# A change to a kernel

A Trainium2 kernel in raw Bass. Each change is traced through the code before it is run; then its result is given, and at the end why.

## The inputs

From the reference program:

~~~python
D_MODEL = 1024
BATCH = 1
SEQ = 256
DEPTH = 1
DEC_BATCH = 8
DEC_SEQ = 4
PAST_LEN = 2048
PAGE_SIZE = 128
D_MIX = D_MODEL
SSD_WIDTH = D_MIX // 2
SSD_HEAD_DIM = 64
SSD_HEADS = SSD_WIDTH // SSD_HEAD_DIM
SSD_GROUPS = 2
HEADS_PER_GROUP = SSD_HEADS // SSD_GROUPS
D_STATE = 128
CONV_W = 4
CONV_DIM = SSD_WIDTH + 2 * SSD_GROUPS * D_STATE
SSD_CHUNK = 128
MLP_WIDTH = D_MIX - SSD_WIDTH
MLP_HEADS = 8
MLP_HEAD_DIM = MLP_WIDTH // MLP_HEADS
MLP_CHUNK = 128
IN_DIM = SSD_WIDTH + CONV_DIM + SSD_HEADS + 2 * MLP_WIDTH
N_EXPERTS = 32
TOP_K = 4
D_FF = D_MODEL
SWIGLU_LIMIT = 7.0
SWIGLU_ALPHA = 1.702
MOE_BLOCK = 128
PLE_DIM = 256
EPS = 1e-6
kernel_name = "hymba_ssd_chunkmlp_moe_step"
~~~

## The kernel

This version passes the check below. Parts that the changes do not touch are left out, as marked.

~~~python
from contextlib import ExitStack
import concourse.bass as bass
from concourse import mybir
ALU = mybir.AluOpType
ACT = mybir.ActivationFunctionType
AX_X = mybir.AxisListType.X
F32 = mybir.dt.float32
BF16 = mybir.dt.bfloat16
I32 = mybir.dt.int32
P = 128
D = 1024
KD = D // P
T_PROMPT, B_S, L_S = 256, 8, 4
# ... lines 14 to 17 left out
NCH = 3
# ... lines 19 to 23 left out
NE, TOPK, FF = 32, 4, 1024
PLE = 256
CAP = 64
PASSES = -(-T // CAP)
NCOL = PASSES * NE + 2
# ... lines 29 to 31 left out
def plan_psum():
# ... lines 33 to 60 left out
    place, full, free, turn = {}, [0] * 8, [0] * 8, {}
    for name, reads, bank in jobs:
# ... lines 63 to 73 left out
def build(nc, I, O):
    PS = plan_psum()
    ctx = ExitStack()
    with ctx:
        def sb(name, shape, dt=F32):
            return ctx.enter_context(nc.sbuf_tensor(name, shape, dt))
        def semaphores(text):
            return {n: ctx.enter_context(nc.semaphore(n)) for n in text.split()}
        ring = sb("ring", [P, 12 * 2048])
# ... lines 83 to 161 left out
        chosen = upper[0:96, 0:CAP].bitcast(BF16).rearrange("p (x s) -> p x s", x=2)
        b_up3 = view(3584, 1024).bitcast(BF16)[0:96]
        b_down3 = view(20988, 512).bitcast(BF16)[0:96]
        rem = view(4608, NCH, D)
        sg, sl, sq = view(4608, 512), view(5120, 512), view(5632, 512)
        act_h = view(6144, 512)
        actT = view(6656, 4, 2, CAP)
        gsel = view(7168, NCH, P)
        aT_flat = aT[:, :, :].rearrange("p k t -> p (k t)")
        xT = aT_flat[:, 0:1024].rearrange("p (x k s) -> p x k s", x=2, k=KD)
        ysb = aT_flat[:, 1024:2048]
        sel = aT_flat[:, 2048:2240].bitcast(BF16).rearrange("p (x c s) -> p x c s", x=2, c=NCH)
        pos_t, gate_t = view(15872, NCH, NCOL), view(16358, NCH, NCOL)
        lgt, mrep, _, gat, ex, prk = (view(16844 + 120 * n, NCH, 40) for n in range(6))
# ... lines 176 to 182 left out
        ones_b = upper[:, CAP:2 * CAP].bitcast(BF16)
# ... lines 184 to 186 left out
        mask_b = small[:, :, :].rearrange("p a b -> p (a b)")[:, CAP:CAP + 48].bitcast(BF16).rearrange("p (c e) -> p c e", c=NCH)
# ... lines 188 to 190 left out
        yout = view(13312, NCH, D)
        w_xbc = ring[:, 0:8192].rearrange("p (k n) -> p k n", k=KD)
        w_zuv = [ring[:, 8192 + 4096 * n:12288 + 4096 * n].rearrange("p (k n) -> p k n", k=KD) for n in range(3)]
        w_zuv3 = ring[:, 8192:20480].rearrange("p (t k n) -> p t k n", t=3, k=KD)
        w_o = ring[:, 0:8192].rearrange("p (k n) -> p k n", k=KD)
        w_dt = ring[:, 20480:20544].rearrange("p (k n) -> p k n", k=KD)
# ... lines 197 to 202 stand in the diff
            return (BODY * N_TILES // N_BUFS) * q + (N_TILES * x + j) // N_BUFS + 1
# ... lines 204 to 211 stand in the diff
        bank_full = [ctx.enter_context(nc.semaphore(f"bank_full{b}")) for b in range(8)]
        bank_free = [ctx.enter_context(nc.semaphore(f"bank_free{b}")) for b in range(8)]
# ... lines 214 to 220 stand in the diff
            "gm_in pre_ok root_ok counted xact_ok xdtd_ok xt_full xt_ready y_full y_ok y_out ygs yn_ok yo_ok ysb_ok z_in")
        piece_in = [ctx.enter_context(nc.semaphore(f"piece_in{q}")) for q in range(5)]
        LAST_U2, LAST_U3, LAST_D0, LAST_D1, LAST_D2 = piece_in
        x_in = [ctx.enter_context(nc.semaphore(f"x_in{c}")) for c in range(NCH)]
        pw_in = [ctx.enter_context(nc.semaphore(f"pw_in{q}")) for q in range(2)]
        w_full = [ctx.enter_context(nc.semaphore(f"w_full{s}")) for s in range(N_BUFS)]
# ... lines 227 to 232 left out
        def filled(eng, name):
            b, full, _, _ = PS[name]
            eng.wait_ge(bank_full[b], full)
            return bank[b]
        def stored(eng, name):
            b, _, _, after = PS[name]
# ... lines 239 to 241 left out
        def freed(name):
            return bank_free[PS[name][0]]
        PP, PP_BANK = [(2, None), (0, 0), (1, 0), (0, 1), (1, 1)], [3, 5, 6, 7, 4]
        PAIRS = BODY * MID // 2
        BANK_END = PS["end_moe"]
        LAST_BANK = [5, 6, 0, 1, 3]
        XT0_BANKS = (2, 5)
        SPLIT = 384
# ... lines 250 to 255 left out
        def over(ap, shape):
            return ap.unsqueeze(2).to_broadcast(shape)
        block = ctx.enter_context(nc.Block())
        @block.sync
        def _(sp):
# ... lines 261 to 263 left out
            sp.dma_start(h[0:T_S, 2, :], I["x_sample"].rearrange("b s d -> (b s) d")).then_inc(x_in[2], 16)
# ... lines 265 to 271 left out
            sp.dma_start(wsp, I["w_spatial"][0].rearrange("h i j -> i h j")).then_inc(S["wsp_in"], 16)
            sp.dma_start(bsn[0:MHEADS, :], I["b_spatial"][0]).then_inc(S["bs_in"], 16)
            sp.dma_start(brow[:, :], I["b_router"][0].partition_broadcast(P)).then_inc(S["brow_in"], 16)
# ... lines 275 to 277 left out
            sp.dma_start(bup_f[:, 512:768], I["b_down"][0].rearrange("e (q n) -> (e q) n", n=256)).then_inc(S["bup_in"], 16)
            sp.dma_start(w_zuv[1], w_in[:, :, o + HEADS:o + HEADS + MLP]).then_inc(S["u_in"], 16)
            sp.dma_start(w_zuv[2], w_in[:, :, o + HEADS + MLP:o + HEADS + 2 * MLP]).then_inc(S["v_in"], 16)
            sp.dma_start(vgb[:, 0, :], I["v_norm_g"][0].partition_broadcast(P)).then_inc(S["vgb_in"], 16)
            sp.dma_start(vgb[:, 1, :], I["v_norm_b"][0].partition_broadcast(P)).then_inc(S["vgb_in"], 16)
            sp.dma_start(wrt[:, :, :], I["w_router"][0].rearrange("(k p) n -> p k n", p=P)).then_inc(S["wrt_in"], 16)
            sp.wait_ge(S["bup_stored"], 96)
            b, full, _, _ = PS["dt"]
            sp.wait_ge(bank_full[b], full)
            sp.dma_start(h0, I["state_ssm"][0].rearrange("b h q n -> b (h q) n").rearrange("b (t p) n -> p b t n", p=P))\
              .then_inc(S["h0_in"], 16)
            b, full, _, _ = PS[("xbc", 7)]
            sp.wait_ge(bank_full[b], full)
            sp.dma_start(w_o, I["w_out"][0].rearrange("(k p) n -> p k n", p=P)).then_inc(S["wo_in"], 16)
            def up_rows(ap, j, first):
                if first:
                    return ap[256 * j:256 * j + 256, :].rearrange("(p a) n -> p (a n)", a=2)
                rows = ap[512 * (j // 2):512 * (j // 2) + 512, :].rearrange("(p a) n -> p a n", a=4)
                return rows[:, 2 * (j % 2):2 * (j % 2) + 2, :].rearrange("p a n -> p (a n)")
            def up_pair(ap, j):
                return ap[256 * j:256 * j + 512, :].rearrange("(p a) n -> p (a n)", a=4)
            def down_rows(ap, j):
                rows = ap.rearrange("(p b) n -> p b n", b=8)
                return rows[:, 4 * j:4 * j + 4, :].rearrange("p b n -> p (b n)")
            def down_pair(ap):
                return ap.rearrange("(p b) n -> p (b n)", b=8)
            def fetch_tile(e, x, j):
                w = I["w_up"][0] if j < UP_TILES else I["w_down"][0]
                w = w[e] if isinstance(e, int) else w[bass.ds(e, 1)].rearrange("e r n -> (e r) n")
                src = up_rows(w, j, isinstance(e, int) and e == 0) if j < UP_TILES else down_rows(w, j - UP_TILES)
                sp.dma_start(tile_of(x, j), src).then_inc(w_full[buf(x, j)], 16)
            def fetch_pair(e, x, j):
                w = I["w_up"][0] if j < UP_TILES else I["w_down"][0]
                w = w[e] if isinstance(e, int) else w[bass.ds(e, 1)].rearrange("e r n -> (e r) n")
                src = up_pair(w, j) if j < UP_TILES else down_pair(w)
                sp.dma_start(tile_of(x, j, 2), src).then_inc(w_full[buf(x, j)], 16)
                sp.sem_inc(w_full[buf(x, j + 1)], 16)
            for j, job in ((2, "zuv2"), (4, ("v", 1)), (5, None), (3, ("u", 1))):
                if job:
                    b, full, _, _ = PS[job]
# ... lines 318 to 324 stand in the diff
            fetch_tile(1, 1, 0)
            fetch_tile(1, 1, 1)
            sp.wait_ge(S["wo_half"], 1)
            fetch_tile(0, 0, 0)
            sp.wait_ge(S["mix_done"], 1)
            parts = bup_split.rearrange("t e n -> (t e) n")
            sp.dma_start(b_up3, parts[:, 0:2 * FF]).then_inc(S["bias_in"], 16)
            sp.dma_start(b_down3, parts[:, 2 * FF:]).then_inc(S["bias_in"], 16)
# ... lines 333 to 347 stand in the diff
            def fetch_wide(i, e, x, js=(0, 2, 4), single=()):
                for j in js:
                    if j in single:
                        fetch(i, e, x, (j, j + 1))
                    elif j == 0:
# ... lines 353 to 372 stand in the diff
            for x in range(BODY):
                fetch_wide(BODY * (last - 1) + x, BODY * (last - 1) + x, x, single=(2,) if x == 3 else ())
            sp.wait_ge(S["npass_ok"], 2)
            n_pass = sp.value_load(npi[0:1, 0:1], min_val=1, max_val=PASSES)
            n_more = sp.value_load(npi[0:1, 1:2], min_val=0, max_val=PASSES - 1)
            with sp.If(n_pass > 1):
                with sp.Fori(0, n_more) as r:
                    for x in range(BODY):
                        fetch_wide(r * NE + BODY * last + x, BODY * last + x, x)
                    with sp.Fori(0, last) as q:
                        for x in range(BODY):
                            fetch_wide(r * NE + NE + BODY * q + x, BODY * q + x, x)
            for x in range(BODY):
# ... lines 386 to 400 stand in the diff
            sp.wait_ge(S["up_full"], n_more * (2 * NE) + 2 * NE - 2)
            src, dst = down_rows(I["w_down"][0][NE - 1], 1), tile_of(3, 5)
            sp.dma_start(dst[:, 0:2048], src[:, 0:2048]).then_inc(w_full[buf(3, 5)], 16)
            sp.dma_start(dst[:, 2048:3072], src[:, 2048:3072]).then_inc(LAST_D1, 16)
            sp.dma_start(dst[:, 3072:4096], src[:, 3072:4096]).then_inc(LAST_D2, 16)
            sp.wait_ge(S["up_full"], n_pass * (2 * NE))
            wpg = I["w_ple_gate"][0].rearrange("(k p) n -> p k n", p=P)
# ... lines 408 to 410 left out
            sp.dma_start(gfin, I["norm_final_g"].partition_broadcast(P)).then_inc(S["gf_in"], 16)
            ypr = O["y_prompt"].rearrange("a (c p) d -> p (a c) d", p=P)
            for n, c in enumerate(ORDER):
                for hf in ((1,) if c == 1 else (0, 1)):
                    half = slice(SPLIT, D) if c == 1 else slice(512 * hf, 512 * hf + 512)
                    sp.wait_ge(S["yo_ok"], 5 if c == 1 else 2 * n + hf + 1)
                    if c < 2:
                        sp.dma_start(ypr[:, c, half], yout[:, c, half]).then_inc(S["y_out"], 16)
                    else:
                        sp.dma_start(O["y_sample"].rearrange("b s d -> (b s) d")[:, half], yout[0:T_S, 2, half])\
# ... lines 421 to 423 left out
        def _(pool):
# ... lines 425 to 430 left out
            pool.affine_select(out=ident[:, :], in_=ident[:, :], compare_op=ALU.not_equal, fill=1.0,
                               base=0, pattern=[[-1, P]], channel_multiplier=1).then_inc(S["ident_ok"], 1)
# ... lines 433 to 470 left out
            with nc.allow_non_contiguous_dma(reason="pairs of gains"):
                pool.dma_start(gmoe2[:, :].rearrange("p (j a) -> p j a", a=2),
                               I["norm_moe_g"][0].rearrange("(j p a) -> p j a", p=P, a=2)).then_inc(S["gm_in"], 16)
                pool.dma_start(gmoe[:, :].rearrange("p (j a) -> p j a", a=4),
                               I["norm_moe_g"][0].rearrange("(j p a) -> p j a", p=P, a=4)).then_inc(S["gm_in"], 16)
# ... lines 476 to 491 left out
            for t in range(1, L_S):
                at = 2 * T_S - B_S + B_S * t
                pool.dma_start(O["new_conv_sample"][0, :, t - 1, :], cv[at:at + B_S, :]).then_inc(S["cv_out"], 16)
# ... lines 495 to 500 left out
            pool.dma_start(O["new_ssm_prompt"][0, 0].rearrange("h q n -> (h q) n").rearrange("(t p) n -> p t n", p=P),
                           xdt[:, 0, :].rearrange("p (t n) -> p t n", t=4)).then_inc(S["hf_out"], 16)
# ... lines 503 to 507 left out
            pool.dma_start(w_pp, I["w_ple_proj"][0].rearrange("(k p) n -> p k n", p=P)).then_inc(S["pr_in"], 16)
            pool.dma_start(prows[:, 0:2, :], I["p_prompt"][0].rearrange("a (c p) d -> p (a c) d", p=P))\
                .then_inc(S["pr_in"], 16)
            pool.dma_start(prows[0:T_S, 2, :], I["p_sample"][0].rearrange("b s d -> (b s) d")).then_inc(S["pr_in"], 16)
# ... lines 512 to 515 left out
            for t in range(3):
                r = slice(NE * t, NE * t + NE)
                pool.tensor_copy(one_hot[r, 0:PASSES * NE].rearrange("p (n e) -> p n e", n=PASSES),
                                 ident[r, r].unsqueeze(1).to_broadcast([NE, PASSES, NE])).then_inc(S["oh_tab"], 1)
                pool.wait_ge(S["oh_tab"], t + 1)
            pool.memset(ones_b, 1.0).then_inc(S["tables"], 1)
            pool.tensor_copy(strict_b, strict[:, :]).then_inc(S["tables"], 1)
            pool.memset(lgt, BIG).then_inc(S["tables"], 1)
            for table, value in ((top4, BIG), (gat, 0.0), (prk, 0.0), (pos_t, -1.0), (gate_t, 0.0)):
                pool.memset(table, value).then_inc(S["tables"], 1)
            def row_rstd(n):
# ... lines 527 to 529 left out
                pool.wait_ge(S["hss"], n + 1)
# ... lines 531 to 533 left out
                for k in range(3):
                    step(pool.tensor_scalar(t, out, v, out, ALU.mult, ALU.mult))
                    last = pool.tensor_scalar(out, t, 1.5, out, ALU.add, ALU.mult)
                    if k == 2:
                        last.then_inc(S["rso_ok"], 1)
                    else:
# ... lines 540 to 546 stand in the diff
            pool.wait_ge(S["ns_out"], 16)
            pool.wait_ge(S["v_out"], 16)
            pool.wait_ge(S["hf_out"], 16)
            pool.wait_ge(S["ns_out"], 16)
        @block.tensor
        def _(pe):
            def open_bank(name):
                b, _, before, _ = PS[name]
                if before:
                    pe.wait_ge(bank_free[b], before)
                return bank[b]
            def close_bank(name, mm):
                mm.then_inc(bank_full[PS[name][0]], 1)
            def keep_clock(n, b, rows):
                for _ in range(n):
                    pe.matmul(bank[b][:, :], rows[:, 0:P], rows[:, 0:P].unsqueeze(1).to_broadcast([P, 4, P]),
                              start=True, stop=True)
            pe.wait_ge(S["idle_ok"], 1)
            keep_clock(8, 7, idle_rows)
            pe.wait_ge(S["ident_ok"], 1)
            pe.wait_ge(S["g_in"], 16)
            o = open_bank("gx")
            close_bank("gx", pe.transpose(o[:, 0:KD], grow[0:KD, :], ident[0:KD, 0:KD]))
            def transposed(name, src, c, k0=0):
                o = open_bank(name)
                for j in range(4):
                    k = k0 + j
                    mm = pe.transpose(o[:, j * ROWS[c]:(j + 1) * ROWS[c]], src[0:ROWS[c], c, k * P:(k + 1) * P],
                                      ident[0:ROWS[c], 0:ROWS[c]])
                close_bank(name, mm)
            def rows_product(tag, c, w, ks=range(KD), first=True, last=True, src=aT, halves=(0, 1), split=False):
                for hf in ((None,) if c == 2 else halves):
                    name = (tag, 2) if c == 2 else (tag, c, hf)
                    o = open_bank(name) if first else bank[PS[name][0]]
                    sums = 2 if split and c == 2 else 1
                    for k in ks:
                        start, stop = first and k - ks[0] < sums, last and ks[-1] - k < sums
                        for f in ((0, 1) if c == 2 else (hf,)):
                            at = T_S * (2 * (k % sums) + f)
# ... lines 586 to 621 left out
            pe.wait_ge(S["rdiag_ok"], NCH)
# ... lines 623 to 628 left out
            for k in range(KD):
                at = T_S * (k % 4)
# ... lines 631 to 728 left out
            pe.wait_ge(S["h0_in"], 16)
# ... lines 730 to 735 left out
            def decode_rows(b):
                stored(pe, ("h0T", b))
                stored(pe, ("h0T", b + 1))
                for n in range(2):
                    for g in range(GROUPS):
                        at = T_S * (2 * n + g)
                        mm = pe.matmul(yos[at:at + T_S, 0:256], cmask[:, g, b + n, :],
                                       h0t[:, (b + n) % 4, 256 * g:256 * g + 256], start=(b == 0), stop=(b == B_S - 2))
                if b < B_S - 2:
                    mm.then_inc(S["h0t_used"], 1)
# ... lines 746 to 842 left out
            def turned_logits(c, ks=range(KD)):
                o = open_bank(("lgT", c)) if ks[0] == 0 else bank[PS[("lgT", c)][0]]
                for k in ks:
                    if k % 4 == 0:
                        stored(pe, ("mT", c, k // 4))
                    at = T_S * (k % 4)
# ... lines 849 to 880 left out
            pe.wait_ge(S["tables"], 2)
# ... lines 882 to 893 left out
            def pass_columns(d):
                at = CAP * (d % 4)
# ... lines 896 to 899 left out
            def chunk_0(ds):
                for d in ds:
                    cols, out = pass_columns(d)
# ... lines 903 to 906 left out
            pe.wait_ge(S["m3_ok"], 1)
            keep_clock(2, 7, parts_0)
            pe.wait_ge(S["sel0_ok"], 4)
            for d in range(KD):
                cols, out = pass_columns(d)
                pe.matmul(out, mbs[0:96, cols], sel[0:96, 0, 2, :], start=(d == 4), stop=False)
# ... lines 913 to 924 left out
            for d in range(KD):
                cols, out = pass_columns(d)
                mm = pe.matmul(out, h[:, 1, cols], sel_rs[:, 1, :], start=False, stop=(d % 4 == 3))
# ... lines 928 to 931 left out
            def gather(x):
                for d in range(KD):
                    cols = slice(4 * P * (d // 4) + d % 4, 4 * P * (d // 4 + 1), 4)
                    out = bank[2][:, CAP * d:CAP * d + CAP]
                    pe.matmul(out, mbs[0:96, cols], sel[0:96, x, 2, :], start=True, stop=False)
                    for c in range(2):
                        for t in range(3):
                            mm = pe.matmul(out, mbf[:, c, t, cols], sel[:, x, c, :], start=False,
                                           stop=(c == 1 and t == 2))
                mm.then_inc(S["xt_full"], 1)
            pe.sem_inc(S["y_full"], 1)
# ... lines 943 to 950 stand in the diff
                    before = scatter_reads(j - 2) if j >= 2 else 0
                    pe.wait_ge(s_free[j % 2], S_READS[j % 2] * m + before + S_BASE)
                    o = bank[5 + j % 2]
                    for f in ((hf,) if c < 2 else (0, 1)):
                        mm = pe.matmul(o[:, :] if c < 2 else o[T_S * f:T_S * f + T_S, :], gselT[:, TOK[c]],
                                       ysb[:, 512 * f:512 * f + 512], start=True, stop=True)
                    mm.then_inc(s_full[j % 2], 1)
            def turn_selection(i, m):
                pe.wait_ge(S["g_ok"], i + 1)
                pe.wait_ge(S["a1_free"], 3 * m + 2)
                for c in range(NCH):
                    mm = pe.transpose(bank[7][:, TOK[c]], gsel[0:ROWS[c], c, :], ident[0:ROWS[c], 0:ROWS[c]])
                mm.then_inc(S["a1_full"], 1)
            def expert(q, x, add_before, first=False, after_pp=False, final=False):
                i, m, odd = BODY * q + x, 2 * q + x // 2, x % 2
                if not first:
                    up_bias(i, odd)
                pe.wait_ge(S["xt_ready"], 1 if first else i + 2)
                for j in range(UP_TILES):
# ... lines 970 to 983 stand in the diff
                    if j < 3:
                        mm.then_inc(S["w_used"], 1)
                    if first and j == 0:
                        for n, c in enumerate(ORDER):
                            mm = pe.matmul(bank[6][0:1, 0:NE], ones_b[0:ROWS[c], 0:1], mask_b[0:ROWS[c], c, :],
# ... lines 989 to 996 left out
                    if final and j == 2:
                        turn_selection(i, m)
                if not final:
                    pe.wait_ge(S["sel_ok"], i + 2)
                    if first:
                        pe.wait_ge(S["m3_ok"], 3)
                    gather(1 - odd)
                    if odd:
                        turn_selection(i, m)
                def turn_act(n):
                    if n == 0:
                        pe.wait_ge(S["a0_free"], i + 1)
                    else:
                        pe.wait_ge(S["a1_free"], 3 * m + 2 * odd + 1)
# ... lines 1011 to 1016 left out
                if not final:
                    turn_act(1)
                pe.wait_ge(S["ysb_ok"], 2 * i + 1)
                for hf in range(2):
                    pe.matmul(bank[4][CAP * hf:CAP * hf + CAP, :], chosen[:, odd, :],
                              b_down3[:, 512 * hf:512 * hf + 512], start=True, stop=False)
                pe.wait_ge(S["a0_free"], i + 2)
                for k in range(8):
                    t, b = divmod(k, 4)
                    if b == 0:
                        pe.wait_ge(w_full[buf(x, UP_TILES + t)], landed(q, x, UP_TILES + t))
                    if final and k == 1:
                        turn_act(1)
                    if final and k in (2, 6, 7):
                        pe.wait_ge({2: LAST_D0, 6: LAST_D1, 7: LAST_D2}[k], 32)
                    if k == 2:
# ... lines 1033 to 1043 stand in the diff
            with pe.Fori(1, MID) as q:
                for x in range(BODY):
                    expert(q, x, x % 2 == 0)
            pe.wait_ge(S["pr_in"], 48)
            pe.wait_ge(S["up_free"], 2 * BODY * MID + 1)
            for k in range(2):
# ... lines 1050 to 1072 left out
            for x in range(BODY):
                expert(n_more * (NE // BODY) + (NE // BODY - 1), x, x % 2 == 0, final=(x == BODY - 1))
# ... lines 1075 to 1104 left out
        def _(act):
# ... lines 1106 to 1110 left out
            act.dma_start(grow[0:KD, :], I["norm_mix_g"][0].rearrange("(k p) -> k p", p=P)).then_inc(S["g_in"], 16)
            def squares(scratch, src, sums, sem, n):
                if n:
                    act.wait_ge(S[sem], n)
                act.activation(scratch, src, ACT.Square, accum_out=sums).then_inc(S[sem], 1)
            act.wait_ge(S["vinit"], 1)
            step(act.activation(junk_x[:, 0:1], ss_x[:, 0:1], ACT.Square))
            for c in range(NCH):
                r = slice(0, ROWS[c])
                act.wait_ge(x_in[c], 16)
                if c == 2:
                    act.dma_start(prow[0:24, :], I["state_conv"][0].rearrange("b k n -> (b k) n")).then_inc(S["par_in"], 16)
                    act.dma_start(prow[24:28, :], I["conv_w"][0]).then_inc(S["par_in"], 16)
                    act.dma_start(prow[28:29, :], I["conv_b"]).then_inc(S["par_in"], 16)
                    act.dma_start(prow[29:30, 0:SSD], I["ssd_norm_g"]).then_inc(S["par_in"], 16)
                    act.dma_start(prow[29:30, SSD:D], I["mlp_out_g"]).then_inc(S["par_in"], 16)
                    act.dma_start(prow[30:31, :], I["norm_moe_g"]).then_inc(S["par_in"], 16)
                    act.dma_start(prow[31:32, :], I["norm_ple_g"]).then_inc(S["par_in"], 16)
                    act.dma_start(pbrow[:, 0:HEADS], I["dt_bias"]).then_inc(S["par_in"], 16)
                    act.dma_start(pbrow[:, HEADS:2 * HEADS], I["a_log"]).then_inc(S["par_in"], 16)
                    act.dma_start(pbrow[:, 2 * HEADS:], I["d_skip"]).then_inc(S["par_in"], 16)
# ... lines 1132 to 1137 left out
            act.wait_ge(freed("par"), PS["par"][2] + 2)
# ... lines 1139 to 1145 left out
            def first_tap(t):
                stored(act, ("xbc", t))
                for out, src in zip(conv_out(t), (xp[:, t, 0:T_PROMPT], xps[:, t, 0:L_S, :])):
                    act.activation(out, src, ACT.Identity, bias=pf[:, t, 4:5], scale=pf[:, t, 0:1]).then_inc(S["tap_ok"], 1)
# ... lines 1150 to 1166 left out
            act.activation(eac, acum, ACT.Exp).then_inc(S["eac_ok"], 1)
            act.activation(dec, dec, ACT.Exp).then_inc(S["eac_ok"], 1)
            act.activation(edec, atot[:, 1, :], ACT.Exp).then_inc(S["eac_ok"], 1)
            act.wait_ge(S["nac_ok"], 2)
# ... lines 1171 to 1190 left out
            act.wait_ge(S["rs_ok"], 1)
# ... lines 1192 to 1209 left out
            def gelu(name, c, dst):
                o = filled(act, (name, c))
                act.activation(dst[:, c, :], o[:, :], ACT.Gelu_apprx_tanh, scale=rs_x[:, c:c + 1]).then_inc(freed((name, c)), 1)
            for b in range(B_S):
                if b >= 4:
                    act.wait_ge(S["h0t_used"], (b - 4) // 2 + 1)
# ... lines 1216 to 1228 left out
            act.wait_ge(S["zuv_ok"], 1)
# ... lines 1230 to 1238 left out
            act.wait_ge(S["rsg_ok"], 1)
            for c in ORDER:
                r = slice(0, ROWS[c])
                for g in range(GROUPS):
                    part = xs[r, c, 256 * g:256 * g + 256]
                    act.activation(part, part, ACT.Copy, scale=rs_g[r, 2 * c + g:2 * c + g + 1]).then_inc(S["yn_ok"], 1)
# ... lines 1245 to 1247 left out
            act.wait_ge(S["rsv_ok"], 1)
            for c in ORDER:
                r = slice(0, ROWS[c])
                act.activation(vs[r, c, :], vs[r, c, :], ACT.Identity, bias=nmr[r, c:c + 1], scale=rs_v[r, c:c + 1])\
                   .then_inc(S["vz_ok"], 1)
# ... lines 1253 to 1265 left out
            def half_squares(hf):
                stored(act, ("wo", 1, hf))
                half = slice(512 * hf, 512 * hf + 512)
                squares(rem[:, 1, half], h[:, 1, half], (ss_o, ss_f2)[hf][:, 1:2], "hss", 2 + hf)
            def part(n, k):
# ... lines 1271 to 1276 left out
                else:
                    act.wait_ge(S["r1_ok"], n + 1)
                    r1 = slice(T_S, 2 * T_S) if c == 2 else r
                    act.activation(mbs[r1, :] if c == 2 else mbf[:, c, 1, :], rem[r1, c, :], ACT.Copy).then_inc(S["m2_ok"], 1)
            def logits_out(c):
                o = filled(act, ("lgT", c))
                act.activation(lgs[:, TOK[c]], o[:, 0:ROWS[c]], ACT.Copy).then_inc(freed(("lgT", c)), 1)
            def gate_exp(n):
# ... lines 1285 to 1287 left out
                act.activation(ex[r, c, 0:NE], lgt[r, c, 0:NE], ACT.Exp, bias=top4[r, c, 7:8]).then_inc(S["gex"], 1)
# ... lines 1289 to 1313 left out
            def expert(q, x, final=False):
                i, m, odd = BODY * q + x, 2 * q + x // 2, x % 2
# ... lines 1316 to 1364 left out
            for hf in range(2):
                half = slice(512 * hf, 512 * hf + 512)
# ... lines 1367 to 1375 left out
            def row_end(n, hf):
                c = ORDER[n]
                r = slice(0, ROWS[c])
                half = slice(512 * hf, 512 * hf + 512)
# ... lines 1380 to 1408 left out
        def _(dve):
# ... lines 1410 to 1568 left out
            for c in range(NCH):
                o = filled(dve, ("cb", c))
                for g in range(GROUPS):
                    n = ROWS[c]
                    part = lmat[c][:, 4 * g:4 * g + 4, :] if c < 2 else lmat_s[:, 4 * g:4 * g + 4, :]
# ... lines 1574 to 1593 left out
            _, _, before, _ = PS["yos"]
# ... lines 1595 to 1597 left out
            for g in range(GROUPS):
                dve.wait_ge(freed("yos"), before + 1 + g)
                part = yoff2[0:T_S, 256 * g:256 * g + 256]
# ... lines 1601 to 1643 left out
            dve.wait_ge(S["h0_in"], 16)
# ... lines 1645 to 1647 left out
            ts(o[:, 0:3 * P], o[:, 0:3 * P], rs_x[:, 2:3], None, ALU.mult).then_inc(S["zuv_ok"], 1)
# ... lines 1649 to 1661 left out
            stt(nmr, mv[:, :, 0], -1.0, rs_v, ALU.mult, ALU.mult).then_inc(S["rsv_ok"], 1)
            dve.wait_ge(S["vgb_in"], 32)
            for n, c in enumerate(ORDER):
                r = slice(0, ROWS[c])
                dve.wait_ge(S["vz_ok"], n + 1)
# ... lines 1667 to 1701 left out
            def residual(n, halves=(0, 1)):
                c = ORDER[n]
                r = slice(0, ROWS[c])
                for m in range(2 if c == 2 else 1):
                    for hf in halves:
                        job = ("wo", 2) if c == 2 else ("wo", c, hf)
                        at = T_S * (2 * m + hf) if c == 2 else 0
                        o = filled(dve, job)
                        if m:
                            dve.wait_ge(freed(job), PS[job][2] + 1 + hf)
                        part = h[r, c, 512 * hf:512 * hf + 512]
                        tt(part, part, o[at:at + ROWS[c], :], ALU.add).then_inc(freed(job), 1)
            def rest(n, k):
# ... lines 1715 to 1722 left out
                else:
                    dve.wait_ge(S["m2_ok"], n + 1)
                    tt(parts[2][r2, :], rem[r1, c, :], parts[1][r1, :], ALU.subtract).then_inc(S["m3_ok"], 1)
# ... lines 1726 to 1744 left out
            dve.wait_ge(S["hf_out"], 16)
# ... lines 1746 to 1751 left out
            dve.wait_ge(S["tables"], 8)
# ... lines 1753 to 1755 left out
            def choose_bias(x, i):
                dve.tensor_copy(chosen[:, x, :], one_hot[:, bass.ds(i, 1)].to_broadcast([96, CAP])).then_inc(S["oh_ok"], 1)
            def pick(x, i):
                at = pos_t[:, :, bass.ds(i, 1)].to_broadcast([P, NCH, CAP])
                tt(sel[:, x, :, :], iota[:, :].unsqueeze(1).to_broadcast([P, NCH, CAP]), at, ALU.is_equal)\
                    .then_inc(S["sel_ok"], 1)
# ... lines 1762 to 1771 left out
            dve.wait_ge(S["hss"], 3)
# ... lines 1773 to 1787 left out
            dve.wait_ge(S["hss"], 4)
# ... lines 1789 to 1815 left out
            def gathered(x, n):
                dve.wait_ge(S["xt_full"], n + 1)
                tt(xT[:, x, :, :], bank[2][:, :].rearrange("p (k s) -> p k s", k=KD), over(gmoe[:, :], [P, KD, CAP]),
                   ALU.mult).then_inc(S["xt_ready"], 1)
            dve.wait_ge(S["gm_in"], 32)
            for hf in range(2):
                ks = slice(4 * hf, 4 * hf + 4)
                dve.wait_ge(S["xt_full"], hf + 1)
                tt(xT[:, 0, ks, :], bank[XT0_BANKS[hf]][:, 0:4 * CAP].rearrange("p (k s) -> p k s", k=4),
                   over(gmoe2[:, ks], [P, 4, CAP]), ALU.mult).then_inc(S["xt_ready"], 1)
# ... lines 1826 to 1831 left out
            tt(sel[:, 0, 0:2, :], iota[:, :].unsqueeze(1).to_broadcast([P, 2, CAP]),
               pos_t[:, 0:2, 0:1].to_broadcast([P, 2, CAP]), ALU.is_equal).then_inc(S["sel_ok"], 1)
# ... lines 1834 to 1841 left out
            for n, c in enumerate(ORDER):
                r = slice(0, ROWS[c])
                dve.wait_ge(S["gex"], n + 1)
                step(dve.tensor_tensor_reduce(gat[r, c, 0:NE], ex[r, c, 0:NE], mask_b[r, c, :], 1.0, 0.0,
                                              ALU.mult, ALU.add, gsum[r, c:c + 1]))
                step(dve.reciprocal(grec[r, c:c + 1], gsum[r, c:c + 1]))
                step(ts(gat[r, c, 0:NE], gat[r, c, 0:NE], grec[r, c:c + 1], None, ALU.mult))
            for p in range(PASSES):
                if p:
# ... lines 1851 to 1857 stand in the diff
                    dve.wait_ge(s_full[j % 2], S_JOBS[j % 2] * m + j // 2 + 1 + S_BASE)
                    for n, f in enumerate((hf,) if c < 2 else (0, 1)):
                        part = h[r, c, 512 * f:512 * f + 512]
                        at = T_S * f if c == 2 else 0
                        before = scatter_reads(j - 2) if j >= 2 else 0
                        dve.wait_ge(s_free[j % 2], S_READS[j % 2] * m + before + n + S_BASE)
# ... lines 1864 to 1875 stand in the diff
                    dve.wait_ge(S["up_full"], 2 * i + 1 + n)
                    cols = bank[n][:, :].rearrange("p (f two) -> p f two", two=2)
                    half = slice(256 * n, 256 * n + 256)
                    ts(sg[:, half], cols[:, :, 0], LIMIT, None, ALU.min).then_inc(S["g_ready"], 1)
                    ts(sl[:, half], cols[:, :, 1], LIMIT, -LIMIT, ALU.min, ALU.max).then_inc(S["up_free"], 1)
                    dve.wait_ge(S["up_free"], 2 * i + 2 + n)
                    stt(sl[:, half], sl[:, half], 1.0, sg[:, half], ALU.add, ALU.mult).then_inc(S["gl_ok"], 1)
                    dve.wait_ge(S["gl_ok"], 2 * i + 1 + n)
                    dve.wait_ge(S["sig_ready"], 2 * i + 1 + n)
# ... lines 1885 to 1890 stand in the diff
                expert(0, x, x == 2)
            with dve.Fori(1, MID) as q:
                for x in range(BODY):
                    expert(q, x, x % 2 == 0)
            dve.wait_ge(S["npass_ok"], 2)
            n_pass = dve.value_load(npi[0:1, 0:1], min_val=1, max_val=PASSES)
# ... lines 1897 to 1905 left out
            for j, ((c, hf), b) in enumerate(zip(SCATTER, LAST_BANK)):
                r = slice(0, ROWS[c])
                dve.wait_ge(s_full[j % 2], n_pass * (NE // 2 * S_JOBS[j % 2]) - S_JOBS[j % 2] + j // 2 + 1 + S_BASE)
                for f in ((hf,) if c < 2 else (0, 1)):
                    part = h[r, c, 512 * f:512 * f + 512]
                    at = T_S * f if c == 2 else 0
                    tt(part, part, bank[b][at:at + ROWS[c], :], ALU.add).then_inc(S["h_ok"], 1)
            turned("nT", 7, [(c, hf) for c in ORDER for hf in range(2)])
            dve.wait_ge(S["fss"], 1)
            rstd(rs_p[:, 2:3], ss_p[:, 2:3], D, "rs_p_ok")
            dve.wait_ge(S["fss"], 3)
            dve.wait_ge(S["rs_p_ok"], 1)
            rstd(rs_p[:, 0:2], ss_p[:, 0:2], D, "rs_p_ok")
            def gated(n, halves=(0, 1)):
                c = ORDER[n]
                r = slice(0, ROWS[c])
                for hf in halves:
                    half = slice(512 * hf, 512 * hf + 512)
# ... lines 1924 to 1927 left out
                    step(tt(pgs[r, c, half], pgs[r, c, half], pp[r, c, half], ALU.mult))
                    tt(h[r, c, half], h[r, c, half], pgs[r, c, half], ALU.add).then_inc(S["hfin"], 1)
            def final(n):
                c = ORDER[n]
                r = slice(0, ROWS[c])
                dve.wait_ge(S["fin_ss"], 2 * n + 2)
                step(tt(ss_f[:, c:c + 1], ss_f[:, c:c + 1], ss_f2[:, c:c + 1], ALU.add))
                rstd(rs_f[:, c:c + 1], ss_f[:, c:c + 1], D)
                for hf in range(2):
                    half = slice(512 * hf, 512 * hf + 512)
# ... lines 1938 to 1940 left out
            for hf in range(2):
                half = slice(512 * hf, 512 * hf + 512)
                dve.tensor_copy(pgs[0:T_S, 2, half], o[T_S * hf:T_S * hf + T_S, :]).then_inc(freed(("pg", 2)), 1)
            for hf in range(2):
                half = slice(512 * hf, 512 * hf + 512)
                dve.wait_ge(freed(("pg", 2)), PS[("pg", 2)][2] + 1 + hf)
# ... lines 1947 to 1950 left out
            dve.wait_ge(S["gf_in"], 16)
# ... lines 1952 to 1954 left out
            for n, piece in enumerate(PIECES):
                stored(dve, ("pg", 1, n))
                step(tt(pgs[:, 1, piece], pgs[:, 1, piece], pp[:, 1, piece], ALU.mult))
                tt(h[:, 1, piece], h[:, 1, piece], pgs[:, 1, piece], ALU.add).then_inc(S["hfin"], 1)
                dve.wait_ge(S["hfin"], 5 + n)
                if n == len(PIECES) - 1:
                    dve.tensor_tensor_reduce(pgs[:, 1, piece], h[:, 1, piece], h[:, 1, piece], 1.0, 0.0,
                                             ALU.mult, ALU.add, ss_o[:, 1:2]).then_inc(S["fin_ss"], 1)
                n_gain = put(tt(yout[:, 1, piece], h[:, 1, piece], gfin[:, piece], ALU.mult))
                if n == len(PIECES) - 2:
                    dve.wait_ge(S["fin_ss"], 7)
# ... lines 1966 to 1972 left out
            dve.wait_ge(S["fin_ss"], 8)
# ... lines 1974 to 2005 left out
~~~

## The check

Each version is built for the chip and then run in the instruction-level simulator with its race detector on. The run must end, and the outputs must be finite and agree with the reference within bounds. A version can fail by a data race, a semaphore race, a deadlock, NaN or inf, wrong values, a read of memory that it has not written, or a refusal by the build. The simulator fills memory that was never written with NaN and refuses most reads of bytes that still belong to an earlier tile.

## Change 1, to the kernel above

~~~diff
--- before.py
+++ after.py
@@ -197,6 +197,8 @@
         h0 = ring[:, 20480:24576].rearrange("p (b t n) -> p b t n", b=B_S, t=4)
         w_pg = ring[:, 0:8192].rearrange("p (k n) -> p k n", k=KD)
         N_TILES, UP_TILES, N_BUFS, BODY, MID = 6, 4, 8, 4, 4
+        IN_TWO = {(1, 2): 3, (1, 3): 0, (2, 0): 4, (2, 1): 5, (2, 5): 1}
+        USED = 9
         def buf(x, j):
             return (N_TILES * x + j) % N_BUFS
         def nth(q, x, j):
@@ -204,8 +206,19 @@
         def tile_of(x, j, n=1):
             r = buf(x, j)
             return ring[:, 4096 * r:4096 * (r + n)] if r < N_TILES else view(7680 + 4096 * (r - N_TILES), 4096 * n)
-        def up_cols(x, j, a, hf, n):
-            row = tile_of(x, j)[:, 2048 * a:2048 * a + 2048]
+        def shifted(q, x, j):
+            return isinstance(q, int) and (q, x) == (0, 1) and j >= 2
+        def placed(q, x, j):
+            if shifted(q, x, j):
+                at = 4096 * buf(x, j) - 2048
+                return ring[:, at:at + 4096]
+            return tile_of(x, j)
+        def row_of(q, x, j, a):
+            if shifted(q, x, j) and j == 2:
+                return ring[:, 0:2048] if a else ring[:, 14336:16384]
+            return placed(q, x, j)[:, 2048 * a:2048 * a + 2048]
+        spare = (aT_flat[:, 1024:2048], rem[:, 2, :])
+        def up_cols(row, hf, n):
             return row.rearrange("p (q h m w) -> p q h m w", h=2, m=2, w=4)[:, :, hf, n, :]
         bank = [ctx.enter_context(nc.psum_tensor(f"bank{b}", [P, 512], F32)) for b in range(8)]
         bup_split = nc.dram_tensor("bup_split", [3, NE, 2 * FF + D], BF16, kind="Internal").ap()
@@ -214,7 +227,7 @@
         S = semaphores(
             "a_ok ach act_ready bias_in oh_ok oh_tab aex_ok anexp a0_free a0_full a1_free a1_full bmask_ok brow_in bs_in bup_in "
             "bup_parts bup_stored cmask_ok consts conv_ok cv_out dec_in dt_in sel8_ok dtabs dtadd dtexp dtln "
-            "eac_ok fin_ss fss g_ok g_ready gex gf_in gl_ok g_in rdiag_ok rs_ok zuv_ok tap_ok nac_ok rsg_ok rsv_ok vz_ok h0_in h0t_used hf_out hfin hss ident_ok idle_ok "
+            "eac_ok fin_ss fss g_ok g_ready gex gf_in gl_ok g_in rdiag_ok rs_ok zuv_ok tap_ok nac_ok rsg_ok rsv_ok vz_ok spare_in h0_in h0t_used hf_out hfin hss ident_ok idle_ok "
             "lexp m1_ok m2_ok m3_ok m_ok mask_ok mix_done mix_ok mss h_ok ngm_ok npass_ok "
             "ns_out pads par_in pch pg_sig pg_sum pp_free pp_full pr_in pt_free pt_full r1_ok rs_p_ok rso_ok sel0_ok sel_ok sig_ready sumsq tables "
             "u_in up_free up_full v_in v_out vch vgb_in vinit vn_ok w_used wmask wo_half wo_in wrt_in wrt_ok wsp_in "
@@ -318,7 +331,13 @@
                     sp.wait_ge(bank_full[b], full)
                 else:
                     sp.wait_ge(S["ns_out"], 16)
-                fetch_tile(0, 0, j)
+                if j < 3 or j > 3:
+                    fetch_tile(0, 0, j)
+            third = up_rows(I["w_up"][0][0], 3, True)
+            next_2 = up_rows(I["w_up"][0][1], 2, False)
+            sp.dma_start(tile_of(0, 3)[:, 0:2048], third[:, 0:2048]).then_inc(w_full[3], 16)
+            sp.wait_ge(w_full[3], 16)
+            sp.dma_start(row_of(0, 1, 2, 0), next_2[:, 0:2048]).then_inc(w_full[3], 16)
             b, full, _, _ = PS[("cat", 1, 0)]
             sp.wait_ge(bank_full[b], full)
             sp.wait_ge(S["hf_out"], 16)
@@ -333,15 +352,20 @@
             b, full, _, _ = PS[("wo", 1, 1)]
             sp.wait_ge(bank_full[b], full)
             fetch_tile(0, 0, 1)
+            b, full, _, _ = PS[("lgT", 1)]
+            sp.wait_ge(bank_full[b], full)
+            sp.wait_ge(S["m3_ok"], 1)
+            for n in range(2):
+                sp.dma_start(spare[n], third[:, 2048 + 1024 * n:3072 + 1024 * n]).then_inc(S["spare_in"], 16)
             def fetch(i, e, x, js=range(N_TILES)):
                 for j in js:
                     before, k = (i - 2, j + 4) if j < 2 else (i - 1, j - 2)
                     if k < 3:
-                        sp.wait_ge(S["w_used"], 4 * before + k + 2)
+                        sp.wait_ge(S["w_used"], 4 * before + k + USED + 1)
                     elif k == 3:
                         sp.wait_ge(S["up_full"], 2 * before + 2)
                     elif k == 4:
-                        sp.wait_ge(S["w_used"], 4 * before + 5)
+                        sp.wait_ge(S["w_used"], 4 * before + USED + 4)
                     else:
                         sp.wait_ge(S["y_full"], before + 2)
                     fetch_tile(e, x, j)
@@ -353,20 +377,50 @@
                         sp.wait_ge(S["y_full"], i)
                         fetch_pair(e, x, 0)
                     elif j == 2:
-                        sp.wait_ge(S["w_used"], 4 * (i - 1) + 3)
+                        sp.wait_ge(S["w_used"], 4 * (i - 1) + USED + 2)
                         fetch_pair(e, x, 2)
                     else:
                         sp.wait_ge(S["up_full"], 2 * (i - 1) + 2)
                         fetch_pair(e, x, 4)
             last = NE // BODY - 1
-            second = up_rows(I["w_up"][0][1], 2, False).rearrange("p (a n) -> p a n", a=2)
+            def half(e, x, j, a, dst):
+                w = I["w_up"][0][e] if j < UP_TILES else I["w_down"][0][e]
+                src = up_rows(w, j, False) if j < UP_TILES else down_rows(w, j - UP_TILES)
+                sp.dma_start(dst, src[:, 2048 * a:2048 * a + 2048]).then_inc(w_full[buf(x, j)], 16)
+            def whole(e, x, j, dst):
+                src = up_rows(I["w_up"][0][e], j, False) if j < UP_TILES else down_rows(I["w_down"][0][e], j - UP_TILES)
+                sp.dma_start(dst, src).then_inc(w_full[buf(x, j)], 16)
+            sp.wait_ge(S["w_used"], 1)
+            half(1, 1, 2, 1, row_of(0, 1, 2, 1))
+            sp.wait_ge(S["w_used"], 2)
+            sp.dma_start(row_of(0, 1, 3, 0), up_rows(I["w_up"][0][1], 3, False)[:, 0:2048]).then_inc(w_full[0], 16)
+            sp.wait_ge(S["w_used"], 3)
+            half(1, 1, 3, 1, row_of(0, 1, 3, 1))
+            sp.wait_ge(S["w_used"], 5)
+            whole(1, 1, 4, placed(0, 1, 4))
+            sp.wait_ge(S["w_used"], 7)
+            whole(1, 1, 5, placed(0, 1, 5))
             for a in range(2):
-                sp.wait_ge(S["w_used"], a + 1)
-                sp.dma_start(tile_of(1, 2)[:, 2048 * a:2048 * a + 2048], second[:, a, :]).then_inc(w_full[buf(1, 2)], 16)
-            fetch(1, 1, 1, range(3, N_TILES))
-            fetch(2, 2, 2, range(0, 2))
-            fetch_wide(2, 2, 2, (2, 4))
-            fetch_wide(3, 3, 3)
+                sp.wait_ge(S["w_used"], 8 + a)
+                half(2, 2, 0, a, row_of(0, 2, 0, a))
+            sp.wait_ge(S["w_used"], 10)
+            half(2, 2, 1, 0, row_of(0, 2, 1, 0))
+            sp.wait_ge(S["y_full"], 2)
+            half(2, 2, 1, 1, row_of(0, 2, 1, 1))
+            for j in (2, 3):
+                sp.wait_ge(S["w_used"], 9 + j)
+                whole(2, 2, j, tile_of(2, j))
+            sp.wait_ge(S["w_used"], 14)
+            whole(2, 2, 4, tile_of(2, 4))
+            sp.wait_ge(S["up_full"], 4)
+            half(2, 2, 5, 0, row_of(0, 2, 5, 0))
+            sp.wait_ge(S["w_used"], 15)
+            half(2, 2, 5, 1, row_of(0, 2, 5, 1))
+            sp.wait_ge(S["w_used"], 17)
+            whole(3, 3, 0, tile_of(3, 0))
+            sp.wait_ge(S["y_full"], 3)
+            whole(3, 3, 1, tile_of(3, 1))
+            fetch_wide(3, 3, 3, (2, 4))
             with sp.Fori(1, last - 1) as q:
                 for x in range(BODY):
                     fetch_wide(BODY * q + x, BODY * q + x, x)
@@ -386,15 +440,15 @@
                 fetch_wide(n_more * NE + BODY * last + x, BODY * last + x, x, (0, 2, 4) if x < 3 else (0,),
                            single=((0,), (0, 2, 4), (0, 2, 4), (0,))[x])
             before = n_more * NE + NE - 2
-            sp.wait_ge(S["w_used"], 4 * before + 2)
+            sp.wait_ge(S["w_used"], 4 * before + USED + 1)
             src, dst = up_rows(I["w_up"][0][NE - 1], 2, False), tile_of(3, 2)
             sp.dma_start(dst[:, 0:2048], src[:, 0:2048]).then_inc(w_full[buf(3, 2)], 16)
             sp.dma_start(dst[:, 2048:4096], src[:, 2048:4096]).then_inc(LAST_U2, 16)
-            sp.wait_ge(S["w_used"], 4 * before + 3)
+            sp.wait_ge(S["w_used"], 4 * before + USED + 2)
             src, dst = up_rows(I["w_up"][0][NE - 1], 3, False), tile_of(3, 3)
             sp.dma_start(dst[:, 0:2048], src[:, 0:2048]).then_inc(w_full[buf(3, 3)], 16)
             sp.dma_start(dst[:, 2048:4096], src[:, 2048:4096]).then_inc(LAST_U3, 16)
-            sp.wait_ge(S["w_used"], 4 * before + 4)
+            sp.wait_ge(S["w_used"], 4 * before + USED + 3)
             src, dst = down_rows(I["w_down"][0][NE - 1], 0), tile_of(3, 4)
             sp.dma_start(dst[:, 0:2048], src[:, 0:2048]).then_inc(w_full[buf(3, 4)], 16)
             sp.dma_start(dst[:, 2048:4096], src[:, 2048:4096]).then_inc(LAST_D0, 16)
@@ -540,7 +594,7 @@
                         step(last)
             row_rstd(0)
             row_rstd(1)
-            pool.wait_ge(S["m3_ok"], 1)
+            pool.wait_ge(S["up_full"], 2)
             pool.memset(gsel, 0.0).then_inc(S["tables"], 1)
             pool.wait_ge(S["v_out"], 16)
             pool.wait_ge(S["hf_out"], 16)
@@ -943,8 +997,8 @@
             for sem in s_full:
                 pe.sem_inc(sem, S_BASE)
             def landed(q, x, j):
-                in_halves = buf(x, j) == buf(1, 2) and not (isinstance(q, int) and (q, x) == (0, 0))
-                return 16 * (nth(q, x, j) + (1 if in_halves else 0))
+                more = [t for t, b in IN_TWO.items() if b == buf(x, j) and (not isinstance(q, int) or q > 0 or t <= (x, j) or (x, j, t) == (1, 2, (1, 3)))]
+                return 16 * (nth(q, x, j) + len(more))
             def scatter(m, jobs):
                 for j in jobs:
                     c, hf = SCATTER[j]
@@ -970,14 +1024,23 @@
                     if first and j == 2:
                         pe.wait_ge(S["xt_ready"], 2)
                     pe.wait_ge(w_full[buf(x, j)], landed(q, x, j))
-                    row_first, last_rows = first and j == 0, final and j >= 2
-                    for n, a in ((0, 0), (1, 0), (0, 1), (1, 1)) if row_first or last_rows else ((0, 0), (0, 1), (1, 0), (1, 1)):
+                    if shifted(q, x, j) and j == 2:
+                        pe.wait_ge(w_full[3], 32)
+                    second = isinstance(q, int) and (q, x) == (0, 1)
+                    by_rows, last_rows = first or (second and j == 3), final and j >= 2
+                    for n, a in ((0, 0), (1, 0), (0, 1), (1, 1)) if by_rows or last_rows else ((0, 0), (0, 1), (1, 0), (1, 1)):
                         if last_rows and (n, a) == (0, 1):
                             pe.wait_ge(LAST_U2 if j == 2 else LAST_U3, 32)
-                        for hf in range(2):
-                            mm = pe.matmul(bank[n][CAP * hf:CAP * hf + CAP, :], xT[:, odd, 2 * j + a, :],
-                                           up_cols(x, j, a, hf, n), start=False, stop=(j == 3 and a == 1))
-                        if row_first and (n, a) == (1, 0):
+                        in_spare = first and (j, a) == (3, 1)
+                        if in_spare and n == 0:
+                            pe.wait_ge(S["spare_in"], 32)
+                        for part in range(2) if in_spare else (None,):
+                            row = row_of(q, x, j, a) if part is None else spare[part]
+                            cols = slice(0, 512) if part is None else slice(256 * part, 256 * part + 256)
+                            for hf in range(2):
+                                mm = pe.matmul(bank[n][CAP * hf:CAP * hf + CAP, cols], xT[:, odd, 2 * j + a, :],
+                                               up_cols(row, hf, n), start=False, stop=(j == 3 and a == 1 and part != 0))
+                        if by_rows and (n, a) == (1, 0):
                             mm.then_inc(S["w_used"], 1)
                         if j == 3 and a == 1:
                             mm.then_inc(S["up_full"], 1)
@@ -1033,11 +1096,11 @@
                         pe.wait_ge(S["a1_free"], 3 * m + 2 * odd + 2)
                     for hf in range(2):
                         mm = pe.matmul(bank[4][CAP * hf:CAP * hf + CAP, :], actT[:, b, t, :],
-                                       tile_of(x, UP_TILES + t)[:, 1024 * b + 512 * hf:1024 * b + 512 * hf + 512],
+                                       placed(q, x, UP_TILES + t)[:, 1024 * b + 512 * hf:1024 * b + 512 * hf + 512],
                                        start=False, stop=(k == 7))
                     if k == 7:
                         mm.then_inc(S["y_full"], 1)
-                    elif k == 3:
+                    elif k == 3 or (k in (1, 5) and isinstance(q, int) and (q, x) in ((0, 0), (0, 1))):
                         mm.then_inc(S["w_used"], 1)
             for x in range(BODY):
                 expert(0, x, x == 2, x == 0)
@@ -1851,7 +1914,6 @@
                     places(p)
                 n = put(dve.tensor_copy(gate_t[:, :, NE * p:NE * p + NE], gat[:, :, 0:NE]))
             after(n)
-            dve.wait_ge(S["tables"], 9)
             def add_pair(m):
                 for j, (c, hf) in enumerate(SCATTER):
                     r = slice(0, ROWS[c])
@@ -1864,12 +1926,18 @@
                         tt(part, part, bank[5 + j % 2][at:at + ROWS[c], :], ALU.add).then_inc(s_free[j % 2], 1)
             def expert(q, x, add_before, final=False):
                 i, m, odd = BODY * q + x, 2 * q + x // 2, x % 2
+                if isinstance(q, int) and (q, x) == (0, 1):
+                    dve.wait_ge(S["g_ok"], 1)
                 if not final:
                     pick(1 - odd, i + 1)
                     choose_bias(1 - odd, i + 1)
-                dve.wait_ge(S["sel_ok"], i + 1)
-                tt(gsel[:, :, CAP * odd:CAP * odd + CAP], sel[:, odd, :, :],
-                   gate_t[:, :, bass.ds(i, 1)].to_broadcast([P, NCH, CAP]), ALU.mult).then_inc(S["g_ok"], 1)
+                def gates():
+                    dve.wait_ge(S["sel_ok"], i + 1)
+                    tt(gsel[:, :, CAP * odd:CAP * odd + CAP], sel[:, odd, :, :],
+                       gate_t[:, :, bass.ds(i, 1)].to_broadcast([P, NCH, CAP]), ALU.mult).then_inc(S["g_ok"], 1)
+                first = isinstance(q, int) and (q, x) == (0, 0)
+                if not first:
+                    gates()
                 if add_before:
                     add_pair(m - 1)
                 for n in range(2):
@@ -1885,6 +1953,9 @@
                     tt(act_h[:, half], sl[:, half], sq[:, half], ALU.mult).then_inc(S["act_ready"], 1)
                 if not final:
                     gathered(1 - odd, i + 2)
+                if first:
+                    dve.wait_ge(S["tables"], 9)
+                    gates()
                 dve.wait_ge(S["y_full"], i + 2)
                 dve.tensor_copy(ysb[CAP * odd:CAP * odd + CAP, 512:1024], bank[4][CAP:2 * CAP, :]).then_inc(S["ysb_ok"], 1)
             for x in range(BODY):
~~~

### Trace

1. The hunks in order.
 - Names: `IN_TWO` (five tiles that arrive as two DMAs), `USED = 9`, `shifted`, `placed`, `row_of`, `spare`; `up_cols` now takes a row. A semaphore `spare_in` is added.
 - SP start: expert 0's tile 3 is split. Row 0 goes to slot 3; row 1 goes to `spare` (1024 columns of `aT_flat`, 1024 of `rem[:, 2, :]`). Expert 1's tile 2 row 0 goes to ring 14336:16384.
 - SP waits on `w_used` move by `USED - 1 = 8`, and the early fetches become finer.
 - Pool: the `gsel` memset waits for `up_full >= 2` instead of `m3_ok`.
 - PE: `landed`, the by-row order, the `w_used` increments, and `placed` in the down product.
 - DVE: the `tables >= 9` wait and expert 0's `gates()` move after `gathered`.

2. Slots. `buf = (6x+j) % 8`; slots 0–5 are in ring, 6 and 7 in the view at 7680. x=0: 0..5. x=1: 6,7,0,1,2,3. x=2: 4,5,6,7,0,1. x=3: 2,3,4,5,6,7. The `IN_TWO` slots 3,0,4,5,1 agree with `buf` of (1,2)→0, (1,3)→1, (2,0)→4, (2,1)→5, (2,5)→1 only for the last three. For (1,2) the value is 3 and for (1,3) it is 0. Question: does that match the DMAs?

3. Semaphore for each early DMA, in 16s.
 - Slot 3: tile (0,3) row 0 gives 16; (1,2) row 0 on `w_full[3]` gives 32; later `whole(1,1,5)` increments `buf(1,5)=3`, giving 48.
 - Slot 0: (0,0) gives 16. `half(1,1,2,1)` goes to `buf(1,2)=0`, giving 32. (1,3) row 0 goes explicitly to `w_full[0]`, giving 48. (2,4) has buf 0, giving 64.
 - Slot 1: (0,1) 16; `half(1,1,3,1)` 32; (2,5) two halves 48 and 64.
 - Slot 2: (0,2) 16; (1,4) 32; (3,0) 48.
 - Slot 4: (0,4) 16; (2,0) halves 32, 48; (3,2) 64. Slot 5: (0,5) 16; (2,1) halves 32, 48; (3,3) 64.
 So `IN_TWO` names the semaphore that takes the extra increment, and it fits.

4. `landed`, q=0. `nth` is `3q + (6x+j)//8 + 1`.
 - (0,3): nth 1, more for slot 3: t=(1,2) <= (0,3) is false, so 16. Right for row 0.
 - (1,2): slot 0, nth 2. t=(1,3) <= (1,2) is false, but the special term adds 1, so 48. That also waits for (1,3) row 0; `w_full[3] >= 32` covers row 0 of tile 2.
 - (1,3): slot 1, nth 2, t=(2,5) no: 32; row 0 is covered by the previous 48.
 - (1,4): 32. (1,5): slot 3, nth 2, t=(1,2) yes: 48.
 - (2,0): slot 4, nth 2+1: 48. (2,1): 48. (2,4): slot 0, nth 3+1: 64. (2,5): slot 1, nth 3+1: 64. (3,2): 64; (3,3): 64.
 - q>0: each of slots 0,1,3,4,5 adds one. At q=1, (0,0) is nth 4, 80 on slot 0: 64 and one more. Agrees. Slots 2, 6, 7 add none. (0,0) at q=0 stays at 16.

5. Question: can a partial sum from two DMAs satisfy a wait early? Slot 3: (0,3) row 0 must finish, because SP waits `w_full[3] >= 16` before the next DMA. Slot 0: (1,2) row 1 and (1,3) row 0 may be in flight together, but the only consumer wait is 48, the full total. Slot 4's halves: PE waits 48, and 32 is awaited by nobody. A wait of 16 on slot 0 is by expert 0 and `w_used >= 1` follows it. Slot 1's (2,5) likewise. Slot 3's 32 and `whole(1,5)` at 48: that DMA follows `w_used >= 7`, which follows PE's wait of 32. Closed.

6. `w_used` counts on PE, x=0 (first). `by_rows` holds for j=0..3: after (n,a)=(1,0) an increment for each j, and `if j < 3` another at tile end. So j0: 1,2; j1: 3,4; j2: 5,6; j3: 7. Down: k=1: 8, k=3: 9, k=5: 10. x=1: tiles 0,1,2: 11,12,13; j=3 by rows: 14; k=1: 15, k=3: 16, k=5: 17. x=2: 18,19,20, k=3: 21; x=3: 22,23,24,25. The old count was five for expert 0 and four later, so expert i's end was 4(i+1)+1. The new end at i>=1 is 17+4(i-1) = 4(i+1)+9. `USED=9` agrees: for i>=2, tile k done is 4i+9+k+1. For `before`=i-1=2 at x=3's pair 2: 4*2+9+2=19, x=2's tile 1. Correct for slots 4,5, which hold (2,0),(2,1). For k=4: 4*before+USED+4 is k==3 of expert `before`. Closed.

7. Overwrites by early DMAs.
 - (1,2) row 1 at `ring[:, 0:2048]`: slot 0 row 0, free at `w_used` 1. Good.
 - (1,3) placed at 4096*1-2048 = 2048:6144; row 0 is slot 0 row 1, free at 2. Row 1 is 4096:6144, slot 1 row 0, free at 3. Good.
 - (1,4) at 6144:10240: slot 1 row 1 (free at 4) and slot 2 row 0 (free at 5). Wait 5. Good.
 - (1,5) at 10240:14336: slot 2 row 1 (free at 6), slot 3 row 0 (free at 7). Wait 7. Good.
 - (1,2) row 0 at 14336:16384, slot 3 row 1, which (0,3) no longer uses. SP's earlier wait for slot 3, `("u", 1)`, is kept for the whole tile.
 - (2,0) row a: slot 4 halves, down tile (0,4). Block b of tile t is columns 1024b; half 0 is read by k=0,1 (w_used 8), half 1 by k=2,3 (9). Good. (2,1) half 0: k=4,5, 10; half 1: k=7, `y_full >= 2` with PE's base increment of 1. Good.

8. x=2's remaining tiles. (2,2),(2,3) in slots 6,7 replace (1,0),(1,1): waits 11 and 12. Good. (2,4) in slot 0, ring 0:4096, held (1,2) row 1 and (1,3) row 0. Wait 14 is the (1,0) matmul of j=3, after both n read row 0. Good. (2,5) half 0, 4096:6144, held (1,3) row 1: `up_full >= 4`. Half 1, 6144:8192, holds (1,4) half 0: 15. Good. (3,0) in slot 2, 8192:12288: (1,4) half 1 (k=3, 16) and (1,5) half 0 columns 10240:12288 (k=5, 17). Wait 17. Good. (3,1) in slot 3, 12288:16384: (1,5) half 1 and (1,2) row 0: `y_full >= 3`. Good. (3,4) goes through `fetch_wide` at `up_full >= 2*2+2 = 6`, slots 6,7. Good.

9. SP ordering versus PE progress. Expert 0's PE needs `spare_in`; SP issues it before any `w_used` wait. The `lgT` and `m3_ok >= 1` waits depend on routing work preceding experts, and PE itself waits `m3_ok` before `gather`. PE's j=0 does not gate them. No cycle shows.

10. Are the `spare` bytes free? `spare[0] = aT_flat[:, 1024:2048]`, the `ysb` area. `aT` is read by the router products; `lgT` for c=1 full means all those reads are over only if c=1 is last; `ORDER` is in an omitted line, though code such as `c == 1` being the split last chunk in the tail and `parts_0` handling place it last. The `lgT` product reads transposed copies stored in omitted lines. `sel` at 2048:2240 and `xT` 0:1024 do not overlap. The first write of `ysb` is after `y_full >= 2`, which follows the spare matmuls. Half 0 of `ysb` is written by ACT in omitted lines, presumably also after the product.

11. `spare[1] = rem[:, 2, :]`, view 4608 + 2048 = 6656:7680. This covers `actT` (6656:7168, 4*2*64 = 512) and `gsel` (7168, 3*128 = 384, to 7552). `gsel`'s memset now waits `up_full >= 2`, after both last reads of the spare. `actT` is written by ACT after PE's `turn_act`, which stands after the tile loop. `rem[:, 2, :]` itself: the chunk-2 remainder is read by ACT for `m2` and by DVE's `m3_ok` step, where `tt(parts[2][r2, :], rem[r1, c, :], ...)` ends with the `m3_ok` increment. n=0 is the first; the passing memset waited the same `m3_ok >= 1` for the same bytes, which indicates c=2 is `ORDER[0]`. It covered 7168:7552, in the middle of `rem[:, 2, :]`, so a full row read is done. `half_squares` writes `rem[:, 1, :]`, 5632:6656, outside. `act_h` (6144:6656) and `sq` are outside too.

12. Partition question on `rem`: for c=2 the rows `r1 = T_S..2T_S` are used as well as `r`; both precede `m3_ok`. Squares scratch for c=2 into `rem[:, 2]` would precede the norm. Closed by the same chain.

13. Moved gate. The old order had `tables >= 9`, then `gates()`. Now DVE expert 0 does the picks first. `pick(1, 1)` writes `sel[:,1]`, and `gates()` for x=0 reads `sel[:,0]`; `sel_ok >= 1` was counted before, still holds. `gates(0)` writes `gsel` after `tables >= 9`, Pool's ninth, which follows `up_full >= 2`. DVE's own loop already waits `up_full` 1 and 2, so no cycle. Expert 1 begins with `g_ok >= 1`, then `pick(0, 2)` overwrites `sel[:,0]`, ordered. PE's `gather(1)` in x=0 needs `sel_ok >= 2`, which comes before; `turn_selection` is only for odd. Pool's later waits are output DMAs, with no reverse dependence.

14. `gathered(1, 2)` stands before the gates on DVE and waits `xt_full >= 3` from PE's `gather`, which needs `sel_ok >= 2` and `m3_ok >= 3`. Both precede. PE then waits `ysb_ok >= 1`, whose increment is from an earlier omitted line or ACT, unchanged. Expert 0's `ysb` write waits `y_full`. No hang.

15. Arithmetic of the spare matmul. Row 1 of tile 3 is 2048 columns arranged (q h m w), 16 per q. `up_cols` of 1024 columns gives q=64, w=4: 256 columns, written to `cols` 256*part. The full row gives 512 in the same q order. The right values land at the right columns. `stop` is true only for part 1; part 0 has `stop=False` in its own columns, but all have `start=False`, so the flag has no effect on data: the Trainium skill (PSUM) states `last_mm` has no observable effect. The simulator's view of a bank group open at its read is a risk. For part=None, `part != 0` is True, as before.

16. `up_full` and by-row `w_used` increments at j=3: order (0,0),(1,0),(0,1),(1,1); `up_full` fires at (0,1) and at (1,1), on the last part. The increment sits inside the n,a loop, after the part loop, so n=0 then n=1, as DVE expects. The first-tile group (`first and j==0`) stays. Operands: x=1 tile 2 row 0 partitions and layout match `up_rows(w, 2, False)`; expert 0 uses `first=True` for `third`, shaped [128, 4096]. Good.

17. The risk in steps 10 and 15 is weighed. In step 15, PSUM columns 0:256 of the last chunk receive matmuls without `stop`, and the bank is read after `up_full`. `up_bias` and earlier rows ran without `stop` too, and the Trainium skill says that the hardware allows a synchronised read mid-group. For step 10, the printed `lgT` wait at full covers the PE reads. The `("wo", 1, 1)` wait before it covers `aT` as the output projection's source. No certain fault appears. The riskiest new access is the spare DMA into `rem[:, 2, :]`, closed by `m3_ok >= 1` before it and `up_full >= 2` before the memset. The forecast is a pass.

Verdict before the run: it passes the check (chance of passing: 72 in 100).

### Result

The version passed the check. It also gave the right result on a Trainium2 chip.

## Why change 1 passed

A near version failed with a semaphore race:

~~~text
SemaphoreRace: SP (I-105) increments semaphore 244:w_full1 from 16 to 32 and is not ordered after PE (I-1685)'s wait for it >= 16, which can be met by SP (I-97) (incremented it to 16) and also by this update: on hardware the wait may pass after either.
~~~

From that version to this one:

~~~diff
--- before.py
+++ after.py
@@ -198,5 +198,5 @@
         w_pg = ring[:, 0:8192].rearrange("p (k n) -> p k n", k=KD)
         N_TILES, UP_TILES, N_BUFS, BODY, MID = 6, 4, 8, 4, 4
-        IN_TWO = {(1, 2): 3, (1, 3): 1, (2, 0): 4, (2, 1): 5, (2, 5): 1}
+        IN_TWO = {(1, 2): 3, (1, 3): 0, (2, 0): 4, (2, 1): 5, (2, 5): 1}
         USED = 9
         def buf(x, j):
@@ -393,7 +393,8 @@
             sp.wait_ge(S["w_used"], 1)
             half(1, 1, 2, 1, row_of(0, 1, 2, 1))
-            for a in range(2):
-                sp.wait_ge(S["w_used"], 2 + a)
-                half(1, 1, 3, a, row_of(0, 1, 3, a))
+            sp.wait_ge(S["w_used"], 2)
+            sp.dma_start(row_of(0, 1, 3, 0), up_rows(I["w_up"][0][1], 3, False)[:, 0:2048]).then_inc(w_full[0], 16)
+            sp.wait_ge(S["w_used"], 3)
+            half(1, 1, 3, 1, row_of(0, 1, 3, 1))
             sp.wait_ge(S["w_used"], 5)
             whole(1, 1, 4, placed(0, 1, 4))
@@ -997,5 +998,5 @@
                 pe.sem_inc(sem, S_BASE)
             def landed(q, x, j):
-                more = [t for t, b in IN_TWO.items() if b == buf(x, j) and (not isinstance(q, int) or q > 0 or t <= (x, j))]
+                more = [t for t, b in IN_TWO.items() if b == buf(x, j) and (not isinstance(q, int) or q > 0 or t <= (x, j) or (x, j, t) == (1, 2, (1, 3)))]
                 return 16 * (nth(q, x, j) + len(more))
             def scatter(m, jobs):
@@ -1039,5 +1040,5 @@
                             for hf in range(2):
                                 mm = pe.matmul(bank[n][CAP * hf:CAP * hf + CAP, cols], xT[:, odd, 2 * j + a, :],
-                                               up_cols(row, hf, n), start=False, stop=(j == 3 and a == 1))
+                                               up_cols(row, hf, n), start=False, stop=(j == 3 and a == 1 and part != 0))
                         if by_rows and (n, a) == (1, 0):
                             mm.then_inc(S["w_used"], 1)
@@ -1926,4 +1927,6 @@
             def expert(q, x, add_before, final=False):
                 i, m, odd = BODY * q + x, 2 * q + x // 2, x % 2
+                if isinstance(q, int) and (q, x) == (0, 1):
+                    dve.wait_ge(S["g_ok"], 1)
                 if not final:
                     pick(1 - odd, i + 1)
~~~

The easiest break was a semaphore shared by two DMAs. In the near version, row 0 of tile (1,3) was issued after `w_used` 2 by `half(1, 1, 3, a, row_of(0, 1, 3, a))` and raised `w_full[1]`. `w_used` 2 comes at the end of PE's tile (0,0), before PE's wait on `w_full[1]` for tile (0,1). I-105 (likely that half) was therefore unordered with I-1685 (likely that wait) and with I-97 (likely `fetch_tile(0, 0, 1)`). The message states the rule. The DMA skill page gives its chip form: two in-flight DMAs on one semaphore can fill a count early.

Now the row ends with `.then_inc(w_full[0], 16)`. PE's wait for 16 there precedes `w_used` 1. No wait asks for 32; `landed(0, 1, 2)` asks for 48, which is 16 + 16 + 16, through the `(x, j, t) == (1, 2, (1, 3))` term. The first raise of `w_full[1]` past 16 now follows `w_used` 3, made by a matmul after PE's wait. On slot 3, `sp.wait_ge(w_full[3], 16)` lets the first DMA land before the second is issued.

The trace in hindsight. The forecast was right. Steps 3 to 6 decided it by recounting the semaphore totals. One sentence of step 5 is false: `w_used` 7 is raised in expert 0's tile 3, after PE's wait for 16 on `w_full[3]`, while PE's wait for 32 there comes later, in expert 1's tile 2. So `w_used` 7 does not order `whole(1, 1, 5, placed(0, 1, 5))`, which raises `w_full[3]` to 48, after that wait, and no printed line does; the run passed, but not for the reason that step 5 gives. Step 5 also has a gap: it clears slots 0, 3 and 4 and "Slot 1's (2,5) likewise", but does not test the 16 to 32 raise of `w_full[1]` by `half(1, 1, 3, 1, ...)`, the place where the near version failed; `w_used` 3 closes it. Steps 10, 12, 14 and 17 lean on left-out lines: `ORDER`, the squares scratch, ACT's `ysb` write and the base of `ysb_ok`, and `up_bias`. For the tested run, the result settles those doubts and step 15's doubt about `stop`.

To carry over. When a later DMA is moved onto a semaphore that already counts an earlier tile, check that its increment is ordered after the consumer's wait for the earlier count, or after the increments which that wait counts, for example through a wait by the issuer that the earlier DMA has landed.
